# A change to a kernel

A Trainium2 kernel in Tile for eight cores. Each change is traced through the code before it is run; then its result is given, and at the end why.

## The inputs

From the reference program:

~~~python
D_MODEL = 1024
BATCH = 1
SEQ = 1024
DEPTH = 1
DEC_BATCH = 1
DEC_SEQ = 512
PAST_LEN = 128
HEAD_DIM = 64
DIFF_HEADS = 4
DIFF_QK_DIM = HEAD_DIM
DIFF_V_DIM = 2 * HEAD_DIM
GQA_HEADS = 8
GQA_KV_HEADS = 2
GQA_GROUP = GQA_HEADS // GQA_KV_HEADS
DIFF_WIDTH = DIFF_HEADS * DIFF_V_DIM
GQA_WIDTH = GQA_HEADS * HEAD_DIM
MIX_WIDTH = DIFF_WIDTH + GQA_WIDTH
COL_SIZES = (DIFF_HEADS * 2 * DIFF_QK_DIM,
             DIFF_HEADS * 2 * DIFF_QK_DIM,
             DIFF_HEADS * DIFF_V_DIM,
             GQA_HEADS * HEAD_DIM,
             GQA_KV_HEADS * HEAD_DIM,
             GQA_KV_HEADS * HEAD_DIM)
IN_COLS = sum(COL_SIZES)
SPLITS = [int(v) for v in np.cumsum(COL_SIZES)[:-1]]
ROPE_THETA = 500000.0
PARTIAL_ROPE_DIM = HEAD_DIM // 4
AXIAL_THETA = 10000.0
GRID_W = 64
Q_BLOCK = 128
N_MEM = 256
XATTN_HEADS = 4
XATTN_HEAD_DIM = D_MODEL // XATTN_HEADS
D_FF = 2816
CONV_WIDTH = 3
EPS = 1e-6
kernel_name = "hybrid_diff_gqa2d_memxattn_convffn_encoder"
~~~

The reference program's inputs, by name, type and shape, before any split over the cores:

~~~text
x_prompt: bfloat16 [1, 1024, 1024]
x_sample: bfloat16 [1, 512, 1024]
mem_prompt: bfloat16 [1, 256, 1024]
mem_sample: bfloat16 [1, 256, 1024]
norm_mix_g: bfloat16 [1, 1024]
w_in: bfloat16 [1, 1024, 2304]
lambda_q1: bfloat16 [1, 64]
lambda_k1: bfloat16 [1, 64]
lambda_q2: bfloat16 [1, 64]
lambda_k2: bfloat16 [1, 64]
diff_subln_g: bfloat16 [1, 128]
gqa_q_norm_g: bfloat16 [1, 64]
gqa_k_norm_g: bfloat16 [1, 64]
w_out: bfloat16 [1, 1024, 1024]
norm_xattn_g: bfloat16 [1, 1024]
norm_mem_g: bfloat16 [1, 1024]
w_xq: bfloat16 [1, 1024, 1024]
w_xkv: bfloat16 [1, 1024, 2048]
w_xo: bfloat16 [1, 1024, 1024]
norm_ffn_g: bfloat16 [1, 1024]
w_up: bfloat16 [1, 1024, 5632]
conv_w: bfloat16 [1, 3, 5632]
conv_b: bfloat16 [1, 5632]
w_down: bfloat16 [1, 2816, 1024]
final_norm_g: bfloat16 [1024]
~~~

## The kernel

This version passes the check below. Parts that the changes do not touch are left out, as marked.

~~~python
import math
from contextlib import ExitStack
import numpy as np
import concourse.bass as bass
from concourse import mybir
F32 = mybir.dt.float32
F32R = mybir.dt.float32r
BF = mybir.dt.bfloat16
F16 = mybir.dt.float16
A = mybir.AluOpType
AF = mybir.ActivationFunctionType
AX = mybir.AxisListType
EPS = 1e-6
NV = 4 * 129 + 2 * 65
def input_shard_spec():
    c = ("core_a", "core_b", "hbm")
    return {"x_prompt": (None, c, None), "x_sample": (None, c, None)}
def _rope(pos, dim, theta):
    inv = theta ** (-np.arange(0, dim, 2, dtype=np.float32) / np.float32(dim))
    ang = pos.astype(np.float32)[:, None] * inv[None, :].astype(np.float32)
    return np.cos(ang), np.sin(ang)
def _tables():
    tab = np.zeros((8, 128, 2, 160), np.float32)
    for c in range(8):
        own = c * 128 + np.arange(128)
        smp = np.concatenate([own[64:], c * 64 + np.arange(64)])
        for t, pos in enumerate((own, smp)):
            cp, sp = _rope(pos, 16, 500000.0)
            cr, sr = _rope(pos // 64, 32, 10000.0)
            cc, sc = _rope(pos % 64, 32, 10000.0)
            tab[c, :, t] = np.concatenate(
                [cp, cp, -sp, sp, cr, cr, cc, cc, -sr, sr, -sc, sc], axis=1
            )
    return tab.reshape(8 * 128, 320)
def kernel(tc, ins, outs):
    nc = tc.nc
    es = ExitStack()
    pid = nc.partition_id()
    G8 = [list(range(8))]
    pat = "R p f -> S p R f"
    w_in = ins["w_in"][0].rearrange("(k p) c -> p k c", p=128)
    def bc(ap, shape):
        return ap.to_broadcast(shape)
    with es:
        nc.scalar.preload_act_table_set("natural_log_exp_and_others")
        P0 = es.enter_context(tc.sbuf_pool(name="p0", bufs=1, reuse_waits="tile"))
        GPC = tc.sbuf_pool(name="gath", bufs=1, side="right", reuse_waits="tile")
        GP = GPC.__enter__()
        PA = tc.sbuf_pool(name="pa", bufs=1, reuse_waits="tile")
        pa = PA.__enter__()
        PSTC = tc.psum_pool(name="pst", bufs=1, reuse_waits="tile")
        pst = PSTC.__enter__()
        def psum(shape, dt, tag):
            return pst.tile(shape, dt, name=tag, tag=tag, bufs={"S": 4, "s2": 2, "m": 1, "o": 1}[tag])
        xs_in, xp_in = ins["x_sample"][0], ins["x_prompt"][0]
        xt = pa.tile([128, 2, 1024], BF, name="xt", tag="t4")
        vmix = pa.tile([8, 128], BF, name="vmix")
        idf = P0.tile([128, 128], F32, name="idf")
        idn = nc.inline_tensor(np.eye(128, dtype=np.float32), name="idn")
        wg = pa.tile([128, 8, 256], BF, name="wg", tag="w4")
        gqk = pa.tile([128, 2, 64], BF, name="gqk")
        nc.sync.dma_start(out=xt[:, 0, :], in_=xp_in[:, :])
        nc.scalar.dma_start(
            out=vmix[:], in_=ins["norm_mix_g"][0].rearrange("(k p) -> k p", p=128)
        )
        nc.sync.dma_start(out=xt[64:128, 1, :], in_=xs_in[:, :])
        nc.scalar.dma_start(out=idf[:], in_=idn[:, :])
        nc.sync.dma_start(out=wg[:], in_=w_in[:, :, 2048:2304])
        nc.scalar.dma_start(out=gqk[:, 0, :], in_=ins["gqa_k_norm_g"][0].partition_broadcast(128))
        nc.scalar.dma_start(out=gqk[:, 1, :], in_=ins["gqa_q_norm_g"][0].partition_broadcast(128))
        def load_in(c0):
            wst = pa.tile([128, 8, 512], BF, name="wst", tag="wst", bufs=3)
            nc.sync.dma_start(out=wst[:], in_=w_in[:, :, c0 : c0 + 512])
            return wst
        wgq = load_in(1536)
        wdk = load_in(512)
        tabd = nc.inline_tensor(_tables(), name="ropetab")
        tab = pa.tile([128, 2, 160], F32, name="tab")
        nc.gpsimd.dma_start(
            out=tab[:].rearrange("p t c -> p (t c)"), in_=tabd[bass.ds(pid * 128, 128), :]
        )
        wv = load_in(1024)
        vec1 = pa.tile([128, 128], BF, name="vec1")
        vec2 = pa.tile([88, 128], BF, name="vec2")
        row = 0
        for nm in ("norm_mem_g", "norm_xattn_g", "norm_ffn_g", "norm_mem_g"):
            nc.sync.dma_start(
                out=vec1[row : row + 8, :], in_=ins[nm][0].rearrange("(k p) -> k p", p=128)
            )
            row += 8
        nc.sync.dma_start(
            out=vec1[32:76, :], in_=ins["conv_b"][0].rearrange("(k p) -> k p", p=128)
        )
        nc.sync.dma_start(
            out=vec1[76:120, :], in_=ins["conv_w"][0, 2].rearrange("(k p) -> k p", p=128)
        )
        nc.sync.dma_start(
            out=vec1[120:128, :], in_=ins["norm_mem_g"][0].rearrange("(k p) -> k p", p=128)
        )
        nc.sync.dma_start(
            out=vec2[:], in_=ins["conv_w"][0, 0:2].rearrange("j (k p) -> (j k) p", p=128)
        )
        ktg = GP.tile([128, 8, 2, 192], F32R, name="ktg")
        ktd = GP.tile([128, 8, 8, 192], F16, name="ktd")
        vag = GP.tile([128, 8, 2, 130], F16, name="vag")
        vad = GP.tile([128, 8, 2, 516], F16, name="vad")
        qtP = GP.tile([128, 8, 128], F32R, name="qtP")
        qtS = GP.tile([128, 8, 64], F32R, name="qtS")
        qtd = GP.tile([128, 8, 192], F16, name="qtd")
        oneb = P0.tile([128, 128], BF, name="oneb")
        nc.vector.memset(oneb[:], 1.0)
        oneh = P0.tile([128, 128], F16, name="oneh")
        nc.vector.memset(oneh[:], 1.0)
        negh = P0.tile([1, 128], F16, name="negh")
        nc.vector.memset(negh[:], -1.0)
        epsT = P0.tile([128, 1], F32, name="epsT")
        nc.vector.memset(epsT[:], EPS)
        vmg = pa.tile([128, 2, 130], F16, name="vmg")
        nc.vector.memset(vmg[:], 1.0)
        vmd = pa.tile([128, 2, 516], F16, name="vmd")
        nc.vector.memset(vmd[:], 1.0)
        augk = [pa.tile([128, 8, 128], F16, name=f"aug{t}", tag=f"aug{t}") for t in range(2)]
        for t in range(2):
            nc.vector.memset(augk[t][:, :, 64:65], -1.0)
        nc.gpsimd.memset(ktg[64:128].bitcast(F32), 0.0)
        nc.gpsimd.memset(ktg[64:65].bitcast(F32), -1.0)
        nc.vector.memset(qtP[64:128].bitcast(F32), 0.0)
        nc.vector.memset(qtS[64:128].bitcast(F32), 0.0)
        idr = P0.tile([128, 128], F32R, name="idr")
        idh = P0.tile([128, 128], F16, name="idh")
        idb = P0.tile([128, 128], BF, name="idb")
        nc.vector.tensor_copy(idb[:], idf[:])
        nc.vector.tensor_copy(idr[:], idf[:])
        nc.vector.tensor_copy(idh[:], idf[:])
        def rsqrt_into(out, ssq, n, parts=128):
            nc.scalar.activation(out, ssq, AF.Ln, bias=epsT[0:parts], scale=1.0 / n)
            return nc.scalar.activation(out, out, AF.Exp, scale=-0.5)
        junk = pa.tile([128, 512], F32, name="junk", tag="gs")[:].bitcast(BF)
        st = pa.tile([128, 8], F32, name="st")
        rx = pa.tile([128, 2], F32, name="rx")
        nc.vector.memset(st[:], 1024.0)
        nc.scalar.activation(junk, xt[:, 0, :], AF.Square, accum_out=st[:, 0:1])
        nc.scalar.activation(
            junk[64:128], xt[64:128, 1, :], AF.Square, accum_out=st[64:128, 1:2]
        )
        rsqrt_into(rx[:], st[:, 0:2], 1024)
        rx8 = pa.tile([128, 2], F32, name="rx8")
        nc.vector.tensor_scalar(out=rx8[:], in0=rx[:], scalar1=0.125, scalar2=None, op0=A.mult)
        vecT = P0.tile([128, 216], F32, name="vecT")
        pv = psum([128, 8], BF, "S")
        nc.tensor.transpose(pv[:], vmix[:], idb[0:8, 0:8])
        nc.vector.tensor_copy(vecT[:, 0:8], pv[:])
        def gcol(base, k):
            return vecT[:, base + k : base + k + 1]
        xT = P0.tile([128, 8, 192], BF, name="xT")
        xgR = pa.tile([128, 8, 192], F32R, name="xgR")
        xgH = pa.tile([128, 8, 192], F16, name="xgH")
        for hf in range(2):
            px = psum([128, 4, 192], BF, "S")
            for kk in range(4):
                k = hf * 4 + kk
                nc.tensor.transpose(px[:, kk, 0:128], xt[:, 0, k * 128 : k * 128 + 128], idb[:])
                nc.tensor.transpose(
                    px[:, kk, 128:192], xt[64:128, 1, k * 128 : k * 128 + 128], idb[64:128, 64:128]
                )
            ks = slice(hf * 4, hf * 4 + 4)
            nc.vector.tensor_tensor(
                out=xgR[:, ks, :], in0=px[:],
                in1=bc(vecT[:, hf * 4 : hf * 4 + 4].unsqueeze(2), [128, 4, 192]), op=A.mult,
            )
            nc.scalar.activation(xT[:, ks, :], px[:], AF.Copy)
            nc.gpsimd.tensor_copy(xgH[:, ks, :], xgR[:, ks, :].bitcast(F32))
        wg32 = pa.tile([128, 8, 128], F32R, name="wg32")
        nc.vector.tensor_copy(wg32[:, 0:4, :], wg[:, 0:4, 0:128])
        nc.scalar.activation(wg32[:, 4:8, :], wg[:, 4:8, 0:128], AF.Copy)
        tA = pa.tile([128, 2, 2, 64], F32, name="tA")
        tB = pa.tile([128, 2, 2, 64], F32, name="tB")
        gk32 = pa.tile([128, 2, 64], F32, name="gk32")
        nc.gpsimd.tensor_copy(gk32[:, 0, :], gqk[:, 0, :])
        nc.gpsimd.tensor_scalar(
            out=gk32[:, 1, :], in0=gqk[:, 1, :], scalar1=0.125, scalar2=None, op0=A.mult
        )
        for w in range(2):
            for t in range(2):
                nc.gpsimd.tensor_tensor(
                    out=tA[:, t, w, :], in0=tab[:, t, 32:96], in1=gk32[:, w, :], op=A.mult
                )
                gsw = gk32[:, w, :].rearrange("p (b s i) -> p b s i", b=2, s=2)
                tbv = tB[:, t, w, :].rearrange("p (b s i) -> p b s i", b=2, s=2)
                tsn = tab[:, t, 96:160].rearrange("p (b s i) -> p b s i", b=2, s=2)
                for s in range(2):
                    nc.gpsimd.tensor_tensor(
                        out=tbv[:, :, s, :], in0=tsn[:, :, s, :], in1=gsw[:, :, 1 - s, :], op=A.mult
                    )
        CE = "vpavpavp"
        def cast_w(src):
            out = []
            for hf in range(2):
                w32 = pa.tile([128, 4, 512], F32R, name="w32", tag="w32", bufs=2)
                for kk in range(4):
                    k = hf * 4 + kk
                    e = CE[k]
                    if e == "v":
                        nc.vector.tensor_copy(w32[:, kk, :], src[:, k, :])
                    elif e == "p":
# ... lines 206 to 209 left out
            return out
        def lhs(x, k, t):
            return x[:, k, 0:128] if t == 0 else x[:, k, 64:192]
        def proj(w, x, t, ps):
            for k in range(8):
                nc.tensor.matmul(ps, lhsT=lhs(x, k, t), rhs=w[k], start=k == 0, stop=k == 7)
        def gqa_norm_rope(ps, t, w, n, out):
            y = pa.tile([128, 512], F32, name="gy", tag="gy", bufs=3)[:, 0 : n * 64]
            sq = pa.tile([128, 512], F32, name="gs", tag="gs")[:, 0 : n * 64]
            ss = pa.tile([128, 8], F32, name="gss", tag="gss", bufs=2)[:, 0:n]
# ... lines 220 to 243 left out
        def diff_tok(w32, t, sc, with_lo, aug):
            pg = psum([128, 512], F32, "s2")
            proj(w32, xgR, t, pg[:])
            y = pa.tile([128, 512], F32, name="dy", tag="gy", bufs=3)
            nc.scalar.activation(y[:], pg[:], AF.Copy, scale=sc)
            y3 = y[:].rearrange("p (h d) -> p h d", d=64)
            ra = pa.tile([128, 8, 16], F32, name="ra", tag="ra", bufs=2)
            rb = pa.tile([128, 8, 16], F32, name="rb", tag="rb", bufs=2)
# ... lines 252 to 267 left out
            else:
                nc.gpsimd.tensor_copy(aug[:, :, 65:128], y3[:, :, 0:63])
        def diff_transpose(augs, dst):
            for hf in range(2):
                pt = psum([128, 4, 192], F16, "S")
# ... lines 273 to 278 left out
                if hf == 0:
                    nc.vector.tensor_copy(dst[:, 0:4, :], pt[:])
                else:
                    nc.scalar.activation(dst[:, 4:8, :], pt[:], AF.Copy)
        cc_cm = tc.collective(
            replica_groups=G8,
            shared_outs=[ktg[0:64], ktd[:], vag[:], vad[:]],
            sems=4,
        )
        cc = cc_cm.__enter__()
        def gather(i, dst, src):
            cc.remote_dma_broadcast_einops(
                dst.rearrange("p r a b -> p r (a b)"), src.rearrange("p a b -> p (a b)"),
                remote_sem=cc.sems[i], repeat=pat,
            )
        wq32 = cast_w(wgq)
        gkr = pa.tile([128, 2, 128], F32R, name="gkr")
# ... lines 296 to 308 left out
        gqr = pa.tile([128, 2, 512], F32R, name="gqr", tag="t4")
# ... lines 310 to 314 left out
        kgm = pa.tile([64, 2, 192], F32R, name="kgm")
# ... lines 316 to 326 left out
        wkv = pa.tile([128, 8, 2, 128], BF, name="wkv", tag="w4")
        wx = ins["w_xkv"][0].rearrange("(k p) c -> p k c", p=128)
        mtt = pa.tile([128, 4, 1024], BF, name="mtt", tag="wst", bufs=3)
# ... lines 330 to 334 left out
        for i in range(2):
            nc.sync.dma_start(out=wkv[:, :, i, :], in_=wx[:, :, bass.ds(pid * 128 + i * 1024, 128)])
        lamv = pa.tile([128, 4, 64], BF, name="lamv")
        for i, nm in enumerate(("lambda_q1", "lambda_k1", "lambda_q2", "lambda_k2")):
            nc.sync.dma_start(out=lamv[:, i, :], in_=ins[nm][0].partition_broadcast(128))
        subg = P0.tile([128, 128], BF, name="subg")
# ... lines 341 to 359 left out
        for t in range(2):
# ... lines 361 to 368 left out
            if t == 0:
                kdm = pa.tile([128, 8, 192], F16, name="kdm")
                diff_transpose(augk, kdm)
                gather(2, ktd[:], kdm[:])
        gather(3, vad[:], vmd[:])
        for i, dst in enumerate((ktg[0:64], vag[:], ktd[:], vad[:])):
            cc.wait_inc(cc.sems[i], 16, acquire=[dst])
        cc_cm.__exit__(None, None, None)
        ATC = tc.sbuf_pool(name="att", bufs=2, side="right", reuse_waits="tile")
        at = ATC.__enter__()
        oT = P0.tile([128, 8, 192], F16, name="oT")
        ktgs = at.tile([128, 2, 512], F32R, name="ktgs", bufs=1)
        ktds = at.tile([128, 8, 512], F16, name="ktds", bufs=1)
        odall = at.tile([128, 2, 2, 128], F32, name="odall", bufs=1)
# ... lines 383 to 390 left out
        sub8 = at.tile([128, 128], F32, name="sub8", bufs=1)
        nc.gpsimd.tensor_scalar(out=sub8[:], in0=subg[:], scalar1=0.8, scalar2=None, op0=A.mult)
        mxa = at.tile([128, 24], BF, name="mxa", bufs=1)
        def rowmax(cols, n):
            pm = pst.tile([1, 512], F32, name="pm", tag="m")
            for i in range(n):
                nc.tensor.matmul(
                    pm[:, i * 128 : i * 128 + 128],
                    lhsT=mxa[:, cols + i : cols + i + 1],
                    rhs=idb[:],
                    start=True,
                    stop=True,
                )
            return pm
        mxp = at.tile([128, 12, 2], F32, name="mxp", bufs=1)
        def stile(i, hf, lhsT, rhs):
            S = psum([128, 512], F32, "S")
            nc.tensor.matmul(S[:], lhsT=lhsT, rhs=rhs, start=True, stop=True)
            nc.vector.tensor_reduce(out=mxp[:, i, hf : hf + 1], in_=S[:], axis=AX.X, op=A.max)
        def spass_g(g):
# ... lines 411 to 424 left out
            for u in range(2):
                h = g * 4 + 2 * u
                S = psum([128, 512], F32, "S")
# ... lines 428 to 441 left out
        def pv_g(g):
            Pt = [at.tile([128, 4, 512], F16, name="P", tag="P", bufs=3) for _ in range(2)]
            P = [Pt[j // 4][:, j % 4, :] for j in range(8)]
# ... lines 445 to 454 left out
            Ps = at.tile([128, 4, 256], F16, name="Ps", tag="Ps")
# ... lines 456 to 469 left out
            O = pst.tile([128, 6, 65], F32, name="O", tag="o")
# ... lines 471 to 489 left out
            rec = at.tile([128, 6], F32, name="rec", tag="rec")
            nc.vector.reciprocal(rec[:], O[:, :, 64])
            on = at.tile([128, 6, 64], F16, name="on", tag="on")
# ... lines 493 to 495 left out
            for u in range(2):
                kt = 4 + 2 * g + u
                po = pst.tile([128, 256], F16, name="po", tag="m")
# ... lines 499 to 505 left out
        def spass_d(h):
# ... lines 507 to 518 left out
            S = psum([128, 512], F32, "S")
# ... lines 520 to 539 left out
        def pv_d(h):
            P = at.tile([128, 2, 8, 128], F16, name="P", tag="P", bufs=3)
# ... lines 542 to 557 left out
            Ps = at.tile([128, 4, 2, 64], F16, name="Ps", tag="Ps")
            s2 = pst.tile([128, 4, 2, 64], F32, name="s2", tag="s2", bufs=2)
# ... lines 560 to 569 left out
            O = pst.tile([128, 3, 129], F32, name="O", tag="o")
# ... lines 571 to 588 left out
            rec = at.tile([128, 3], F32, name="rec", tag="recd")
            recn = at.tile([128, 3], F32, name="recn", tag="recn")
# ... lines 591 to 594 left out
            t1 = at.tile([128, 2, 128], F32, name="t1", tag="t1", bufs=1)
# ... lines 596 to 608 left out
            sq = at.tile([128, 2, 128], F32, name="sq", tag="sq", bufs=1)
            ss = at.tile([128, 2], F32, name="ss", tag="ss")
# ... lines 611 to 615 left out
            oh = at.tile([128, 2, 128], F16, name="oh", tag="oh")
# ... lines 617 to 621 left out
            po = pst.tile([128, 192], F16, name="po", tag="m")
# ... lines 623 to 627 left out
        augq = [pa.tile([128, 8, 128], F16, name=f"aug{t}", tag=f"aug{t}") for t in range(2)]
# ... lines 629 to 637 left out
        lp = pa.tile([128, 2, 64], F32, name="lp")
        ls = pa.tile([128, 2], F32, name="ls")
# ... lines 640 to 642 left out
        le = pa.tile([128, 2], F32, name="le")
        nlam = P0.tile([128, 1], F32, name="nlam")
# ... lines 645 to 649 left out
        mT = pa.tile([128, 8, 512], F16, name="mT", tag="wst", bufs=3)
        rm = pa.tile([128, 4], F32, name="rm")
        junk2 = pa.tile([128, 512], F32, name="junk2", tag="gs")[:].bitcast(BF)
# ... lines 653 to 655 left out
        dg = pa.tile([128, 4, 128], F16, name="dg")
# ... lines 657 to 673 left out
        mine = P0.tile([128, 1024], F16, name="mine")
# ... lines 675 to 699 left out
        WP = es.enter_context(tc.sbuf_pool(name="wproj", bufs=7, reuse_waits="tile"))
        def load_half(pool, nm, hf):
            w = pool.tile([128, 4, 1024], BF, name="w8", tag="w8")
            nc.sync.dma_start(
                out=w[:],
                in_=ins[nm][0, hf * 512 : hf * 512 + 512, :].rearrange("(k p) c -> p k c", p=128),
            )
            return [w[:, k, :] for k in range(4)]
        def load_proj(nm, order=(0, 1)):
            parts = {hf: load_half(WP, nm, hf) for hf in order}
            return parts[0] + parts[1]
        wu = ins["w_up"][0].rearrange("(k p) c -> p k c", p=128)
        def load_up(pool, c):
            w = pool.tile([128, 2, 8, 256], BF, name="w8", tag="w8")
            for i in range(2):
                nc.sync.dma_start(out=w[:, i], in_=wu[:, :, i * 2816 + c * 256 : i * 2816 + c * 256 + 256])
            return w
        def load_dn(pool, c):
            n = 4 if c < 5 else 2
            w = pool.tile([128, 4, 1024], BF, name="w8", tag="w8")
            nc.sync.dma_start(
                out=w[:, 0:n, :],
                in_=ins["w_down"][0, c * 512 : c * 512 + n * 128, :].rearrange("(k p) c -> p k c", p=128),
            )
            return [w[:, k, :] for k in range(n)]
        mall = P1.tile([128, 8, 1024], F16, name="mall")
        ccx = tc.collective(replica_groups=G8, shared_outs=[mall[:]], sems=1)
        cm = ccx.__enter__()
        cm.remote_dma_broadcast_einops(mall[:], mine[:], remote_sem=cm.sems[0], repeat=pat)
        cm.wait_inc(cm.sems[0], 16, acquire=[mall[:]])
        ccx.__exit__(None, None, None)
        w_out = load_proj("w_out", (1, 0))
# ... lines 732 to 734 left out
        x1T = P1.tile([128, 8, 192], F32, name="x1T")
        fing = P1.tile([128, 1024], BF, name="fing")
# ... lines 737 to 741 left out
        def accumulate(pool, w, src, order):
            pgs = [pool.tile([128, 2, 256], F32, name="S", tag="S", bufs=4) for _ in range(4)]
# ... lines 744 to 754 left out
        def finish(pool, sb, pgs, w, src, k, prev, nxt, hg, gbase):
# ... lines 756 to 760 left out
            pss = pool.tile([128, 192], F32, name="pss", tag="m")
            for q in range(4):
# ... lines 763 to 766 left out
                sqt = sb.tile([128, 2, 192], BF, name="sqt", tag="sqt", bufs=2)
# ... lines 768 to 782 left out
            r = sb.tile([128, 192], F32, name="r", tag="r")
            r2_last[0] = rsqrt_into(r[:], pss[:], 1024)
            return r
        hg = P1.tile([128, 8, 192], F16, name="hg")
# ... lines 787 to 789 left out
        nc.vector.tensor_scalar(out=r1[:], in0=r1[:], scalar1=0.0625, scalar2=None, op0=A.mult)
        PSTC.__exit__(None, None, None)
        ATC.__exit__(None, None, None)
        GPC.__exit__(None, None, None)
        W2C = tc.sbuf_pool(name="w2", bufs=8, side="right", reuse_waits="tile")
        W2 = W2C.__enter__()
        for c in range(1, 9):
            ups[c] = load_up(W2, c)
        XPC = tc.sbuf_pool(name="xp", bufs=2, side="right", reuse_waits="tile")
        xp = XPC.__enter__()
        PSXC = tc.psum_pool(name="psx", bufs=1, reuse_waits="tile")
        psx = PSXC.__enter__()
        qx = xp.tile([128, 8, 192], F16, name="qx", bufs=1)
        ox = xp.tile([128, 8, 192], F16, name="ox", bufs=1)
        oxb = xp.tile([128, 8, 4], F16, name="oxb", bufs=1)
        mk = mall[:, :, 0:512]
        mv = mall[:, :, 512:1024].rearrange("p s (m c) -> p s m c", c=128)
        mrow = xp.tile([1, 4, 192], F16, name="mrow", bufs=1)
        for h in range(4):
            pq = psx.tile([128, 2, 256], F32, name="S", tag="S", bufs=4)
            for i in range(2):
                dt = 2 * h + i
                for k in range(8):
                    nc.tensor.matmul(
                        pq[:, i, 0:192], lhsT=w_xq[k][:, dt * 128 : dt * 128 + 128], rhs=hg[:, k, :],
                        start=k == 0, stop=k == 7,
                    )
            nc.vector.tensor_tensor(
                out=qx[:, 2 * h : 2 * h + 2, :], in0=pq[:, :, 0:192],
                in1=bc(r1[:].unsqueeze(1), [128, 2, 192]), op=A.mult,
            )
            Sx = psx.tile([128, 2, 256], F32, name="Sx", tag="x", bufs=3)
            for i in range(2):
                nc.tensor.matmul(
                    Sx[:, 0, :], lhsT=qx[:, 2 * h + i, 0:128], rhs=mk[:, 2 * h + i, 0:256],
                    start=i == 0, stop=i == 1,
                )
            for i in range(2):
                nc.tensor.matmul(
                    Sx[0:64, 1, :], lhsT=qx[:, 2 * h + i, 128:192], rhs=mk[:, 2 * h + i, 256:512],
                    start=i == 0, stop=i == 1,
                )
            mc = xp.tile([128, 2], BF, name="mc", tag="mc")
            nc.vector.tensor_reduce(out=mc[:, 0:1], in_=Sx[:, 0, :], axis=AX.X, op=A.max)
            nc.vector.tensor_reduce(out=mc[0:64, 1:2], in_=Sx[0:64, 1, :], axis=AX.X, op=A.max)
            pr = psx.tile([1, 192], F32, name="pr", tag="m")
            nc.tensor.matmul(pr[:, 0:128], lhsT=mc[:, 0:1], rhs=idb[:], start=True, stop=True)
            nc.tensor.matmul(
                pr[:, 128:192], lhsT=mc[0:64, 1:2], rhs=idb[0:64, 0:64], start=True, stop=True
            )
            nc.scalar.activation(mrow[:, h, :], pr[:], AF.Copy)
        for h in range(4):
            s2 = psx.tile([128, 2, 192], F32, name="s2x", tag="x", bufs=3)
            nc.tensor.matmul(
                s2[:], lhsT=negh[:], rhs=bc(mrow[:, h : h + 1, :], [1, 2, 192]),
                start=True, stop=False, skip_group_check=True,
            )
            for mt in range(2):
                for i in range(2):
                    last = mt == 1 and i == 1
                    nc.tensor.matmul(
                        s2[:, mt, 0:128], lhsT=mk[:, 2 * h + i, mt * 128 : mt * 128 + 128],
                        rhs=qx[:, 2 * h + i, 0:128], start=False, stop=False, skip_group_check=True,
                    )
                    nc.tensor.matmul(
                        s2[:, mt, 128:192], lhsT=mk[:, 2 * h + i, 256 + mt * 128 : 256 + mt * 128 + 128],
                        rhs=qx[:, 2 * h + i, 128:192], start=False, stop=last, skip_group_check=True,
                    )
            px_ = xp.tile([128, 2, 192], F16, name="px_", tag="px_")
            nc.scalar.activation(px_[:], s2[:], AF.Exp)
            psm = psx.tile([128, 192], F32, name="psm", tag="m")
            for mt in range(2):
                nc.tensor.matmul(psm[:], lhsT=oneh[:], rhs=px_[:, mt, :], start=mt == 0, stop=mt == 1)
            rs = xp.tile([128, 192], F32, name="rs", tag="rs")
            nc.scalar.activation(rs[:], psm[:], AF.Ln)
            nc.scalar.activation(rs[:], rs[:], AF.Exp, scale=-1.0)
            pox = psx.tile([128, 2, 192], F32, name="pox", tag="x", bufs=3)
            for i in range(2):
                for c0, n, b in ((0, 128, 0), (128, 64, 2)):
                    for mt in range(2):
                        nc.tensor.matmul(
                            pox[:, i, c0 : c0 + n], lhsT=mv[:, 2 * h + i, b + mt, :],
                            rhs=px_[:, mt, c0 : c0 + n], start=mt == 0, stop=mt == 1,
                        )
            nc.vector.tensor_tensor(
                out=ox[:, 2 * h : 2 * h + 2, :], in0=pox[:],
                in1=bc(rs[:].unsqueeze(1), [128, 2, 192]), op=A.mult,
            )
            for i, c in enumerate((0, 127, 128, 191)):
                nc.gpsimd.tensor_copy(oxb[:, 2 * h : 2 * h + 2, i], ox[:, 2 * h : 2 * h + 2, c])
        ups[9] = load_up(WP, 9)
        ups[10] = load_up(WP, 10)
        dn = []
        for c in range(6):
            dn += load_dn(WP, c)
        x1b = xp.tile([128, 8, 4], F32, name="x1b", bufs=1)
        for i, c in enumerate((0, 127, 128, 191)):
            nc.gpsimd.tensor_copy(x1b[:, :, i], x1T[:, :, c])
        x2T = xp.tile([128, 8, 192], F32, name="x2T", bufs=1)
        hT = P1.tile([128, 8, 196], F16, name="hT")
        hall = P1.tile([128, 10, 4, 8], F16, name="hall")
        nc.gpsimd.memset(hall[:, 0], 0.0)
        nc.gpsimd.memset(hall[:, 9], 0.0)
        pgs = accumulate(psx, w_xo, ox, tuple(range(8)))
        pb = psx.tile([128, 8, 4], F32, name="pb", tag="x", bufs=3)
        for dt in range(8):
            for k in range(8):
                nc.tensor.matmul(
                    pb[:, dt, :], lhsT=w_xo[k][:, dt * 128 : dt * 128 + 128], rhs=oxb[:, k, :],
                    start=k == 0, stop=k == 7,
                )
        nb = xp.tile([128, 8, 4], F32, name="nb", bufs=1)
        sqb = xp.tile([128, 8, 4], BF, name="sqb", bufs=1)
        rb = xp.tile([128, 4], F32, name="rbx", bufs=1)
        hb = xp.tile([128, 4, 8], F16, name="hb", bufs=1)
        nc.vector.tensor_tensor(out=nb[:], in0=pb[:], in1=x1b[:], op=A.add)
        nc.vector.tensor_tensor(out=sqb[:], in0=nb[:], in1=nb[:], op=A.mult)
        psb = psx.tile([128, 4], F32, name="psb", tag="x", bufs=3)
        for k in range(8):
            nc.tensor.matmul(psb[:], lhsT=oneb[:], rhs=sqb[:, k, :], start=k == 0, stop=k == 7)
        rsqrt_into(rb[:], psb[:], 1024)
        nc.vector.tensor_tensor(
            out=nb[:], in0=nb[:], in1=bc(vecT[:, 16:24].unsqueeze(2), [128, 8, 4]), op=A.mult
        )
        nc.vector.tensor_tensor(
            out=hb[:].rearrange("p a k -> p k a"), in0=nb[:],
            in1=bc(rb[:].unsqueeze(1), [128, 8, 4]), op=A.mult,
        )
        hdst = hall[:, 1:9].rearrange("p r a b -> p r (a b)")
        with tc.collective(replica_groups=G8, shared_outs=[hdst], sems=1) as c2:
            c2.remote_dma_broadcast_einops(
                hdst, hb[:].rearrange("p a b -> p (a b)"), remote_sem=c2.sems[0], repeat=pat
            )
            r2 = finish(psx, xp, pgs, w_xo, ox, 7, x1T, x2T, hg, 16)
            for k0 in range(0, 8, 2):
                ks = slice(k0, k0 + 2)
                nc.vector.tensor_tensor(
                    out=hT[:, ks, 1:129], in0=hg[:, ks, 0:128],
                    in1=bc(r2[:, 0:128].unsqueeze(1), [128, 2, 128]), op=A.mult,
                )
                nc.gpsimd.tensor_tensor(
                    out=hT[:, ks, 131:195], in0=hg[:, ks, 128:192],
                    in1=bc(r2[:, 128:192].unsqueeze(1), [128, 2, 64]), op=A.mult,
                )
            c2.wait_inc(c2.sems[0], 16, acquire=[hdst])
        for col, off, which in ((0, 0, 1), (129, 2, 0), (130, 0, 3), (195, 2, 2)):
            nc.vector.tensor_copy(
                hT[:, :, col : col + 1].rearrange("p k o -> p o k"),
                hall[:, bass.ds(pid + off, 1), which, :],
            )
        x2h = P1.tile([128, 8, 192], F16, name="x2h")
        nc.gpsimd.tensor_copy(x2h[:], x2T[:])
        with tc.issue_after(r2_last[0].ins):
            nc.scalar.preload_act_table_set("silu_and_others")
        PSXC.__exit__(None, None, None)
        XPC.__exit__(None, None, None)
        FSC = tc.sbuf_pool(name="fs", bufs=2, side="right", reuse_waits="tile")
        FS = FSC.__enter__()
        PSFC = tc.psum_pool(name="psf", bufs=1, reuse_waits="tile")
        psf = PSFC.__enter__()
        def conv(pu, ct):
            t0 = FS.tile([128, 194], F32, name="t0", tag="t0")
            nc.scalar.activation(
                t0[:], pu[:, 1:195], AF.Identity, bias=gcol(32, ct), scale=gcol(172, ct)
            )
            t1 = FS.tile([128, 194], F32, name="t1", tag="t1f")
            nc.vector.scalar_tensor_tensor(
                out=t1[:], in0=pu[:, 0:194], scalar=gcol(128, ct), in1=t0[:], op0=A.mult, op1=A.add
            )
            t2 = FS.tile([128, 194], F32, name="t2", tag="t2f", bufs=4)
            nc.vector.scalar_tensor_tensor(
                out=t2[:], in0=pu[:, 2:196], scalar=gcol(76, ct), in1=t1[:], op0=A.mult, op1=A.add
            )
            return t2
        acs = FS.tile([128, 22, 194], F16, name="acs", bufs=1)
        for ft in range(22):
            w = ups[ft // 2]
            f = ft % 2
            cv = []
            for i in range(2):
                pu = psf.tile([128, 196], F32, name="pu", tag="pu", bufs=8)
                for k in range(8):
                    nc.tensor.matmul(
                        pu[:], lhsT=w[:, i, k, f * 128 : f * 128 + 128], rhs=hT[:, k, :],
                        start=k == 0, stop=k == 7,
                    )
                cv.append(conv(pu, i * 22 + ft))
            sa = FS.tile([128, 194], F32, name="sa", tag="sa")
            silu = nc.scalar.activation(sa[:], cv[0][:], AF.Silu)
            nc.gpsimd.tensor_tensor(out=acs[:, ft, :], in0=sa[:], in1=cv[1][:], op=A.mult)
        with tc.issue_after(silu.ins):
            nc.scalar.preload_act_table_set("natural_log_exp_and_others")
        tc.no_sync_barrier()
        PSFC.__exit__(None, None, None)
        PSDC = tc.psum_pool(name="psd", bufs=1, reuse_waits="tile")
        psf = PSDC.__enter__()
        yo = FS.tile([128, 2, 1024], BF, name="yo", bufs=1)
        yf = FS.tile([128, 512], F32, name="yf", bufs=1)
        ya = [W2.tile([128, 8, 512], BF, name="w8", tag="w8") for _ in range(2)]
        ys_ = [W2.tile([64, 8, 512], BF, name="w8", tag="w8") for _ in range(2)]
        yps = [psf.tile([128, 512], F32, name=f"yp{i}") for i in range(2)]
        ss = FS.tile([128, 4], F32, name="fss", bufs=1)
        jk = FS.tile([128, 512], BF, name="jk", tag="jk")
        for hf in range(2):
            sl = slice(hf * 512, hf * 512 + 512)
            for dt in range(4 * hf, 4 * hf + 4):
                nc.tensor.matmul(
                    yps[hf][:, dt % 4 * 128 : dt % 4 * 128 + 128], lhsT=x2h[:, dt, 0:128], rhs=idh[:],
                    start=dt % 4 == 0, stop=False, skip_group_check=True,
                )
            for ft in range(22):
                nc.tensor.matmul(
                    yps[hf][:], lhsT=acs[:, ft, 0:128], rhs=dn[ft][:, sl],
                    start=False, stop=ft == 21, skip_group_check=True,
                )
            nc.scalar.activation(jk[:], yps[hf][:], AF.Square, accum_out=ss[:, hf : hf + 1])
            if hf == 0:
                nc.vector.tensor_tensor(out=yf[:], in0=yps[hf][:], in1=fing[:, sl], op=A.mult)
        nc.vector.tensor_tensor(out=ss[:, 2:3], in0=ss[:, 0:1], in1=ss[:, 1:2], op=A.add)
        rsqrt_into(ss[:, 3:4], ss[:, 2:3], 1024)
        nc.scalar.activation(yo[:, 0, 0:512], yf[:], AF.Copy, scale=ss[:, 3:4])
        nc.vector.scalar_tensor_tensor(
            out=yo[:, 0, 512:1024], in0=yps[1][:], scalar=ss[:, 3:4], in1=fing[:, 512:1024],
            op0=A.mult, op1=A.mult,
        )
        ccm = tc.collective(
            replica_groups=G8, shared_outs=[ya[0][:], ya[1][:], ys_[0][:], ys_[1][:]], sems=4
        )
        c3 = ccm.__enter__()
        for hf in range(2):
            c3.remote_dma_broadcast_einops(
                ya[hf][:], yo[:, 0, hf * 512 : hf * 512 + 512], remote_sem=c3.sems[hf], repeat=pat
            )
        yst = psf.tile([128, 8, 64], F32, name="yst")
        for dt in range(8):
            for ft in range(22):
                nc.tensor.matmul(
                    yst[:, dt, :], lhsT=dn[ft][:, dt * 128 : dt * 128 + 128], rhs=acs[:, ft, 130:194],
                    start=ft == 0, stop=ft == 21,
                )
        ysb = FS.tile([128, 8, 64], F32, name="ysb", bufs=1)
        yt = psf.tile([64, 1024], F32, name="yt")
        for hf in range(2):
            ks = slice(hf * 4, hf * 4 + 4)
            nc.vector.tensor_tensor(out=ysb[:, ks, :], in0=yst[:, ks, :], in1=x2h[:, ks, 128:192], op=A.add)
            for dt in range(hf * 4, hf * 4 + 4):
                nc.tensor.transpose(yt[:, dt * 128 : dt * 128 + 128], ysb[:, dt, :], idf[:])
        ss2 = FS.tile([64, 4], F32, name="fss2", bufs=1)
        jk2 = FS.tile([64, 512], BF, name="jk2", tag="jk2")
        for hf in range(2):
            nc.scalar.activation(
                jk2[:], yt[:, hf * 512 : hf * 512 + 512], AF.Square, accum_out=ss2[:, hf : hf + 1]
            )
        nc.vector.tensor_tensor(out=ss2[:, 2:3], in0=ss2[:, 0:1], in1=ss2[:, 1:2], op=A.add)
        rsqrt_into(ss2[:, 3:4], ss2[:, 2:3], 1024, 64)
        for hf in range(2):
            sl = slice(hf * 512, hf * 512 + 512)
            nc.vector.scalar_tensor_tensor(
                out=yo[0:64, 1, sl], in0=yt[:, sl], scalar=ss2[:, 3:4], in1=fing[0:64, sl],
                op0=A.mult, op1=A.mult,
            )
            c3.remote_dma_broadcast_einops(
                ys_[hf][:], yo[0:64, 1, sl], remote_sem=c3.sems[2 + hf], repeat=pat
            )
        for hf in range(2):
            c3.wait_inc(c3.sems[hf], 16, acquire=[ya[hf][:]])
        for hf in range(2):
            c3.wait_inc(c3.sems[2 + hf], 16, acquire=[ys_[hf][:]])
        ccm.__exit__(None, None, None)
        o0 = outs[0][0].rearrange("(r p) c -> p r c", p=128)
        o1 = outs[1][0].rearrange("(r p) c -> p r c", p=64)
        for hf in range(2):
            nc.sync.dma_start(out=o0[:, :, hf * 512 : hf * 512 + 512], in_=ya[hf][:])
        for hf in range(2):
            nc.sync.dma_start(out=o1[:, :, hf * 512 : hf * 512 + 512], in_=ys_[hf][:])
        PSDC.__exit__(None, None, None)
        FSC.__exit__(None, None, None)
        W2C.__exit__(None, None, None)
~~~

## The check

Each version is built for the chip and then run in the instruction-level simulator with its race detector on. The run must end, and the outputs must be finite and agree with the reference within bounds. A version can fail by a data race, a semaphore race, a deadlock, NaN or inf, wrong values, a read of memory that it has not written, or a refusal by the build. The simulator fills memory that was never written with NaN and refuses most reads of bytes that still belong to an earlier tile. Tile gives a tile its slot at its first write; tiles of one tag take their slots in the order in which the code first writes them, while other ready work may be reordered; a deadlock over slots is found when the kernel is built. The race detector takes semaphore waits and drains, with what follows from them, as order. Queue order serves between TensorE's matmuls and transposes, except in the row-tile case below; on another engine it does not order a compute instruction's write after an earlier compute instruction's read, whatever the distance. It also counts as data races, when nothing orders them, two engines on one PSUM bank and 32-partition quadrant, reads included; two matmuls from different row tiles of one tiling mode into one bank and quadrant; and two Pool instructions in which different Q7 cores both read or both write the same 16 partitions, the cores being counted from each operand's start partition. A wait on an engine's compute instruction covers its earlier compute instructions. Most reads of SBUF or PSUM bytes last written under another tensor's name are refused, padding included.

## Change 1, to the kernel above

~~~diff
--- before.py
+++ after.py
@@ -2,6 +2,8 @@
 from contextlib import ExitStack
 import numpy as np
 import concourse.bass as bass
+from concourse.libnrt import PhysicalAddress
+from concourse.replica_groups import get_dma_mask_from_physical, logical_to_physical_core_id
 from concourse import mybir
 F32 = mybir.dt.float32
 F32R = mybir.dt.float32r
@@ -987,6 +989,8 @@
         yf = FS.tile([128, 512], F32, name="yf", bufs=1)
         ya = [W2.tile([128, 8, 512], BF, name="w8", tag="w8") for _ in range(2)]
         ys_ = [W2.tile([64, 8, 512], BF, name="w8", tag="w8") for _ in range(2)]
+        for t in (*ya, *ys_):
+            nc.vector.memset(t[:], 0.0)
         yps = [psf.tile([128, 512], F32, name=f"yp{i}") for i in range(2)]
         ss = FS.tile([128, 4], F32, name="fss", bufs=1)
         jk = FS.tile([128, 512], BF, name="jk", tag="jk")
@@ -1016,10 +1020,30 @@
             replica_groups=G8, shared_outs=[ya[0][:], ya[1][:], ys_[0][:], ys_[1][:]], sems=4
         )
         c3 = ccm.__enter__()
-        for hf in range(2):
-            c3.remote_dma_broadcast_einops(
-                ya[hf][:], yo[:, 0, hf * 512 : hf * 512 + 512], remote_sem=c3.sems[hf], repeat=pat
-            )
+        def to_rank0(pieces):
+            for arm in tc.SwitchCoreId([mybir.EngineType.Pool], n=512):
+                rank = arm.logical % 8
+                base = arm.logical - rank
+                dst = logical_to_physical_core_id(base, arm.node_id_4)
+                pa0 = PhysicalAddress.from_phys(dst, node_id=arm.node_id_4)
+                mask = get_dma_mask_from_physical(arm.pa.phys, dst)
+                for sem, buf, piece in pieces:
+                    c3.remote_dma(
+                        buf[:, rank, :], piece, remote_sem=sem, pid=pa0.pnc,
+                        routing_id=pa0.rid, dma_engine_mask=mask,
+                    )
+                if rank == 0:
+                    total = sum(
+                        bin(
+                            get_dma_mask_from_physical(
+                                logical_to_physical_core_id(base + r, arm.node_id_4), dst
+                            )
+                        ).count("1")
+                        for r in range(8)
+                    )
+                    for sem, buf, piece in pieces:
+                        c3.wait_inc(sem, total, acquire=[buf[:]])
+        to_rank0([(c3.sems[hf], ya[hf], yo[:, 0, hf * 512 : hf * 512 + 512]) for hf in range(2)])
         yst = psf.tile([128, 8, 64], F32, name="yst")
         for dt in range(8):
             for ft in range(22):
@@ -1048,13 +1072,7 @@
                 out=yo[0:64, 1, sl], in0=yt[:, sl], scalar=ss2[:, 3:4], in1=fing[0:64, sl],
                 op0=A.mult, op1=A.mult,
             )
-            c3.remote_dma_broadcast_einops(
-                ys_[hf][:], yo[0:64, 1, sl], remote_sem=c3.sems[2 + hf], repeat=pat
-            )
-        for hf in range(2):
-            c3.wait_inc(c3.sems[hf], 16, acquire=[ya[hf][:]])
-        for hf in range(2):
-            c3.wait_inc(c3.sems[2 + hf], 16, acquire=[ys_[hf][:]])
+        to_rank0([(c3.sems[2 + hf], ys_[hf], yo[0:64, 1, hf * 512 : hf * 512 + 512]) for hf in range(2)])
         ccm.__exit__(None, None, None)
         o0 = outs[0][0].rearrange("(r p) c -> p r c", p=128)
         o1 = outs[1][0].rearrange("(r p) c -> p r c", p=64)
~~~

### Trace

1. Hunks in order.
   - Imports: `PhysicalAddress`, `get_dma_mask_from_physical` and `logical_to_physical_core_id` are added. They touch no memory.
   - After `ys_`: `for t in (*ya, *ys_): nc.vector.memset(t[:], 0.0)` writes four W2 tiles, tag `w8`.
   - After `c3`: the broadcasts of `yo[:, 0]` on sems 0 and 1 are replaced by `to_rank0`. It runs Pool arms over core ids, issues a `remote_dma` into `buf[:, rank, :]`, and waits only when `rank == 0`.
   - After the sample half: the broadcasts on sems 2 and 3 and all four `wait_inc(..., 16, ...)` are removed, and a second `to_rank0` is added.

2. Slots of the memset tiles. W2 has `bufs=8`, and `ups[1]` to `ups[8]` took the slots. `ya[0]`, `ya[1]`, `ys_[0]`, `ys_[1]` are the 9th to 12th tiles, so they inherit the slots of `ups[1]` to `ups[4]`. Each is 8*512*2 = 8192 bytes per partition, the same as `[2, 8, 256]` BF, so no space is added. The readers of `ups[1..4]` are matmuls with ft from 2 to 9, which end without needing anything from these memsets. The memsets sit on Vector after the last conv work in program order, so no slot cycle forms.

3. Legality of the memsets. They are BF writes into SBUF on Vector, with 128 or 64 partitions starting at 0. No 4-byte PSUM rule applies. The memset gives every byte an owner under the new tile name before any read.

4. Can a peer's write reach rank 0's `ya` before rank 0's own memset? The memset is traced before `ccm.__enter__()`, and `shared_outs` names all four buffers. The collective already had to hold peers off those slots while `ups[1..4]` were in use, because the baseline's first write to `ya` came from peers. A local write to the same tiles is one more earlier access for that entry to follow. The `shared_outs=[ya[0][:], ya[1][:], ys_[0][:], ys_[1][:]]` argument closes this as far as printed lines can.

5. Shapes of the sends. For rank 0, `buf[:, 0, :]` on `ya` is `[128, 512]` and the piece `yo[:, 0, 0:512]` is `[128, 512]`. For rank 3 with hf=1 the destination is `ya[1][:, 3, :]` and the source is columns 512 to 1023. For rank 7 on `ys_`, `[64, 512]` meets `yo[0:64, 1, 512:1024]`. All indices stay within 8 ranks, and the eight destinations are disjoint.

6. Are the sources written before they leave? `yo[:, 0, 0:512]` comes from the scalar Copy and `yo[:, 0, 512:1024]` from the vector op, both traced before the first `to_rank0`. `yo[0:64, 1, sl]` is written for both hf before the second call. Tile orders these across engines from tracked reads and writes. Later writes touch only `yo[0:64, 1]`, which is disjoint from the first pieces.

7. Semaphore values. Each buffer has its own semaphore: sems 0 and 1 for `ya`, 2 and 3 for `ys_`. The old count of 16 belonged to an eight-destination broadcast. The new count is `total`, the sum over r=0..7 of the set bits in the mask from r to `dst`, and each sender passes its own mask as `dma_engine_mask`. If a remote DMA posts one increment per engine in its mask, the wait needs every engine of all eight senders. The Trainium skill's DMA page says an intermediate count does not tell which bytes landed; waiting for the whole sum satisfies that warning. No increment from another buffer can fill the sum.

8. Does rank 0's Pool wait block anything its peers need? The first wait on rank 0 holds Pool until every rank has sent its `ya` pieces. Peers send after their own `yo` work and need only the collective's readiness, set at entry. Rank 0's `yst` matmuls, the Vector adds and the Scalar squares that follow do not use Pool. The second `to_rank0` queues behind the first wait, and peers' sends do not depend on rank 0's sample data. No cycle is visible.

9. Arms. `arm.logical % 8` gives the rank and `base` the group start. With base 0, logical 5 gives rank 5, destination core 0, slot 5. Logical 0 sends to itself and then waits, with its own mask counted at r=0. `pid=pa0.pnc` and `routing_id=pa0.rid` both describe the destination. Whether an internal limit refuses 512 arms cannot be seen in these lines, so nothing is charged here.

10. The output reads. `nc.sync.dma_start(out=o0[:, :, ...], in_=ya[hf][:])` and the `o1` pair remain outside any arm, so every core executes them. On rank 0 the `acquire=[buf[:]]` in its arm precedes them, and the eight slots hold the gathered rows.

11. What do ranks 1 to 7 hold in `ya` and `ys_`? For rank 3, the memset writes zeros. Its own sends go to core 0's slot 3, not its own buffer, and no other rank targets core 3. No wait is run because `if rank == 0` is false. So its `ya[0]`, `ya[1]`, `ys_[0]` and `ys_[1]` stay entirely zero.

12. Those zeros are then stored. Rank 3's four output DMAs fill all of its `outs[0]` and `outs[1]` with 0.0. In the kernel before, `wait_inc(c3.sems[hf], 16, acquire=[ya[hf][:]])` ran on every core after a broadcast to all eight, so each core stored the complete result. After the change seven of eight do not. The zeros are finite and legally written, so neither NaN nor an unwritten read arises.

13. Do the printed lines mark only rank 0's output as the result? `input_shard_spec` names the two inputs and nothing for the outputs, and the stores are unconditional on all cores. No line declares the other seven copies unused. If a reader takes only the first core's copy, step 10 makes that copy correct.

14. Weighing. Slots, shapes, sources, counts and the Pool waits hold together, and the memset race is covered by `shared_outs`. The certain consequence is that ranks 1 to 7 store zeros as their full outputs on every schedule. The forecast is finite wrong values on those cores, with the main doubt being whether only rank 0's copy is compared. The careful addressing and counting show an intended working path rather than a stub.

Verdict before the run: it gives wrong values (chance of passing: 42 in 100).

### Result

The version passed the check.

## Why change 1 passed

A near version read memory that it had not written, or went out of bounds:

~~~text
concourse.bass_interp.WorkerFailure: Worker process crashed during simulation: 4 (exit code 1), 5 (exit code 1), 6 (exit code 1), 7 (exit code 1), 8 (exit code 1)
Worker 4 raised RuntimeError: Attempt to read data for sbuf tensor w8_2805 (id: 365) accessed memory that's potentially conflicting with
- w8_1549 (line 715, id: 162)
(The other workers' errors are in this exception's `raised`, and on stderr.)
~~~

From that version to this one:

~~~diff
--- before.py
+++ after.py
@@ -990,4 +990,6 @@
         ya = [W2.tile([128, 8, 512], BF, name="w8", tag="w8") for _ in range(2)]
         ys_ = [W2.tile([64, 8, 512], BF, name="w8", tag="w8") for _ in range(2)]
+        for t in (*ya, *ys_):
+            nc.vector.memset(t[:], 0.0)
         yps = [psf.tile([128, 512], F32, name=f"yp{i}") for i in range(2)]
         ss = FS.tile([128, 4], F32, name="fss", bufs=1)
~~~

The place most likely to break is the unconditional store `nc.sync.dma_start(out=o0[:, :, hf * 512 : hf * 512 + 512], in_=ya[hf][:])`. After the change peers send only to rank 0, and the wait is announced only under `if rank == 0`. On the other seven cores no send writes `ya` or `ys_`, yet every core still reads them. The line that keeps this legal is `nc.vector.memset(t[:], 0.0)`: it writes the inherited `w8` slots under the new tile names.

The near version differs only by that loop. Workers 4 to 8 crashed, and worker 4's message says a read of `w8_2805` met bytes potentially conflicting with `w8_1549`, an earlier tile of that tag. The deciding rule comes from the check: most reads of SBUF or PSUM bytes last written under another tensor's name are refused.

On rank 0 the eight `buf[:, rank, :]` slots fill each buffer. `c3.wait_inc(sem, total, acquire=[buf[:]])` holds that core's later reads until the count; it parks no engine. The stores follow the arms, and a dependent after the join waits for the largest total announced.

The other ranks store zeros. Since the check passed, their copies likely do not enter the comparison with the reference; no printed line states this.

On a chip. No chip run of this version is shown, and a pass in the simulator leaves that open.

The trace in hindsight. Steps 11 and 12 found the right fact, zeros in `ya` and `ys_` on ranks 1 to 7. Step 13 then asked whether those copies count. Step 14 was right that ranks 1 to 7 store zeros on every schedule; its forecast of wrong values leaned toward those copies being compared, which no printed line says, though it named that as its main doubt. Code that names `to_rank0`, sums the masks for core 0 alone and zeroes the buffers elsewhere points to rank 0's copy being the result; that was evidence, not proof.

Step 3 named the memset's ownership of the bytes, and step 12 rightly concluded that the stores read no unwritten bytes. The near version's message names the tile and not the reading instruction, but the output stores are the only printed reads of these four tiles.

Step 8 is false in saying that the wait "holds Pool" and that the second call "queues behind the first wait". By default `wait_inc` executes nothing and holds no engine; later accesses to `acquire=` buffers wait. Its conclusion of no cycle survives. Step 9's "and then waits" and step 14's "the Pool waits" repeat the same error.

Step 11's "no wait is run" overlooks the join, which pads the other arms' count up to the largest total.

To carry over. When an all-core broadcast becomes a gather to one rank, check that every core's remaining reads of the receive buffers have a write under that tile's name, and settle which core's output is compared before calling the others' filler wrong.
